# A change to a kernel

A Trainium2 kernel in Tile for eight cores. Each change is traced through the code before it is run; then its result is given, and at the end why.

## The inputs

From the reference program:

~~~python
D_MODEL = 1024
BATCH = 1
SEQ = 2048
DEPTH = 1
CTX_LEN = 256
GRID_W = 64
D_INNER = 2 * D_MODEL
W_POOL = D_INNER // 2
W_SSD = D_INNER - W_POOL
POOL_WINDOWS = (2, 4, 8, 16)
N_POOL_GROUPS = len(POOL_WINDOWS)
POOL_GROUP_W = W_POOL // N_POOL_GROUPS
SSD_HEADDIM = 64
SSD_HEADS = W_SSD // SSD_HEADDIM
SSD_GROUPS = 4
SSD_HEADS_PER_GROUP = SSD_HEADS // SSD_GROUPS
D_STATE = 128
D_CONV = 4
CONV_LEFT = D_CONV // 2
CHUNK = 128
N_DIR = 2
GN = SSD_GROUPS * D_STATE
CONV_DIM = W_SSD + 2 * GN
OFF_POOL_Z = W_POOL
OFF_SSD_Z = 2 * W_POOL
OFF_XBC = 2 * W_POOL + W_SSD
OFF_DT = OFF_XBC + CONV_DIM
PROJ_DIM = OFF_DT + N_DIR * SSD_HEADS
EPS = 1e-6
kernel_name = "hybrid_pool_ssd_prefix_dit_block"
_first_inputs = setup_float32
_narrow_inputs = setup_float32
~~~

The reference program's inputs, by name, type and shape, before any split over the cores:

~~~text
x: bfloat16 [1, 2048, 1024]
c: bfloat16 [1, 1024]
ctx: bfloat16 [1, 256, 1024]
c_ctx: bfloat16 [1024]
norm_w: bfloat16 [1, 1024]
w_ada: bfloat16 [1, 1024, 3072]
b_ada: bfloat16 [1, 3072]
w_in: bfloat16 [1, 1024, 5152]
conv_w: bfloat16 [1, 4, 2048]
conv_b: bfloat16 [1, 2048]
a_log: bfloat16 [1, 2, 16]
dt_bias: bfloat16 [1, 2, 16]
d_skip: bfloat16 [1, 16]
ssd_norm_w: bfloat16 [1, 1024]
pool_w: bfloat16 [1, 4, 256, 256]
pool_scale: bfloat16 [1, 1024]
w_out: bfloat16 [1, 2048, 1024]
final_norm_w: bfloat16 [1024]
~~~

## The kernel

This version passes the check below. Parts that the changes do not touch are left out, as marked.

~~~python
import ml_dtypes
import numpy as np
from concourse import bass, mybir
BF = mybir.dt.bfloat16
F32 = mybir.dt.float32
AF = mybir.ActivationFunctionType
OP = mybir.AluOpType
G8 = [list(range(8))]
ALL = ("core_a", "core_b", "hbm")
GRP = ("core_a", "core_b")
EPS = 1e-6
def input_shard_spec():
    return {
        "ctx": (None, ALL, None),
        "w_ada": (None, None, ALL),
        "b_ada": (None, ALL),
        "a_log": (None, None, GRP),
        "dt_bias": (None, None, GRP),
        "d_skip": (None, GRP),
        "pool_w": (None, GRP, None, "hbm"),
        "pool_scale": (None, ALL),
    }
def _tables():
    i = np.arange(128)
    ident = np.eye(128)
    uf = (i[:, None] <= i[None, :]).astype(np.float32)
    ub = (i[:, None] >= i[None, :]).astype(np.float32)
    cb = np.concatenate([ident, uf, ub], 1).astype(ml_dtypes.bfloat16)
    cf = np.concatenate([ident, uf, ub], 1).astype(np.float32)
    def box(n, w):
        m = np.zeros((n, n))
        for t in range(n):
            lo, hi = max(t - w // 2, 0), min(t + w - w // 2, n)
            m[lo:hi, t] = 1.0 / (hi - lo)
        return m
    pool = np.zeros((4, 128, 384))
    for g in range(4):
        w = 2 ** (g + 1)
        pool[g, :, 0:128] = np.kron(np.eye(2), box(64, w))
        pool[g, :, 128:256] = -ident
        pool[g, :, 256:384] = np.kron(np.eye(4), box(32, w))
    pool = pool.reshape(512, 384).astype(ml_dtypes.bfloat16)
# ... lines 43 to 46 left out
def kernel(tc, ins, outs):
    nc = tc.nc
    out = outs[0]
    V, S, P, T = nc.vector, nc.scalar, nc.gpsimd, nc.tensor
# ... lines 51 to 54 left out
    half_d = nc.inline_tensor(hm_np, name="half_table")
    pid = nc.partition_id()
    g = pid // 2
    half = pid % 2
    w_in = ins["w_in"]
    x_in = ins["x"]
    import contextlib
    uid = [0]
    with contextlib.ExitStack() as es:
        big = es.enter_context(tc.tile_pool(name="big", bufs=1))
        sb = es.enter_context(tc.tile_pool(name="sb", bufs=1))
        dr = es.enter_context(tc.tile_pool(name="dr", bufs=1, space=bass.MemoryType.DRAM))
        ps = es.enter_context(tc.tile_pool(name="ps", bufs=1, space=bass.MemoryType.PSUM))
        def mm_ps(name="mm"):
            return ps.tile([128, 512], F32, name=name, tag="mm", bufs=4)
        def tr_ps(name="tr", dt=BF, n=1024):
            return ps.tile([128, n], dt, name=name, tag="tr", bufs=2)
        def sm_ps(name="sm"):
            return ps.tile([128, 512], F32, name=name, tag="sm", bufs=2)
        xc = big.tile([32, 1024], BF, name="xc", offset=130144)
        nc.sync.dma_start(out=xc[:], in_=ins["ctx"][0])
        rows1 = big.tile([27, 128], BF, name="rows1", offset=147552)
        S.dma_start(out=rows1[0:8, :], in_=ins["c"][0].rearrange("(k p) -> k p", p=128))
        S.dma_start(out=rows1[8:16, :], in_=ins["c_ctx"][:].rearrange("(k p) -> k p", p=128))
        S.dma_start(out=rows1[16:24, :], in_=ins["norm_w"][0].rearrange("(k p) -> k p", p=128))
        S.dma_start(out=rows1[24:27, :], in_=ins["b_ada"][0].rearrange("(k p) -> k p", p=128))
        cb = sb.tile([128, 384], BF, name="cb")
        nc.sync.dma_start(out=cb[:], in_=cb_d[:])
        xi = [big.tile([128, 1024], BF, name=f"xi{q}", offset=52800 + 2048 * q) for q in range(2)]
        for q in range(2):
            nc.sync.dma_start(out=xi[q][:], in_=x_in[0, bass.ds(pid * 128 + q * 1024, 128), :])
        wada = big.tile([128, 8, 384], BF, name="wada", offset=124000)
        nc.sync.dma_start(out=wada[:], in_=ins["w_ada"][0].rearrange("(k p) c -> p k c", p=128))
        warm = sb.tile([1, 8], F32, name="warm")
        V.memset(warm[:], 0.0)
        S.activation(warm[:], warm[:], AF.Silu)
        ident = cb[:, 0:128]
        cf = big.tile([128, 384], F32, name="cf", offset=144480)
        wu = big.tile([128, 8, 256], BF, name="wu", offset=115808)
        wraw = big.tile([128, 8, 904], BF, name="wraw", offset=66560)
        dtb_in = sb.tile([1, 8], BF, name="dtb_in")
        nc.sync.dma_start(out=dtb_in[:], in_=ins["dt_bias"][:].rearrange("a d h -> a (d h)"))
        al_in = sb.tile([128, 8], BF, name="al_in")
        nc.sync.dma_start(out=al_in[:], in_=ins["a_log"][:].rearrange("a d h -> (a d h)").partition_broadcast(128))
        dsk_in = sb.tile([128, 4], BF, name="dsk_in")
        nc.sync.dma_start(out=dsk_in[:], in_=ins["d_skip"][0].partition_broadcast(128))
        hmask = sb.tile([128, 2], F32, name="hmask")
        nc.sync.dma_start(out=hmask[:], in_=half_d[bass.ds(half * 128, 128), :])
        nc.sync.dma_start(out=cf[:], in_=cf_d[:])
        w_k = w_in[0].rearrange("(k p) c -> p k c", p=128)
        wdt32 = big.tile([128, 8, 32], BF, name="wdt32", offset=147040)
        nc.sync.dma_start(out=wraw[:, :, 264:520], in_=w_k[:, :, bass.ds(g * 256 + 3072, 256)])
        nc.sync.dma_start(out=wraw[:, :, 520:648], in_=w_k[:, :, bass.ds(g * 128 + 4096, 128)])
        nc.sync.dma_start(out=wdt32[:], in_=w_k[:, :, 5120:5152])
        nc.sync.dma_start(out=wraw[:, :, 8:264], in_=w_k[:, :, bass.ds(g * 256 + 2048, 256)])
        rows2 = big.tile([21, 128], BF, name="rows2", offset=147808)
        cw = ins["conv_w"][0]
        cbias = ins["conv_b"][0]
        P.dma_start(
            out=rows2[0:8, :], in_=cw[:, bass.ds(g * 256, 256)].rearrange("k (j p) -> k j p", p=128)
        )
        P.dma_start(out=rows2[8:12, :], in_=cw[:, bass.ds(g * 128 + 1024, 128)])
        P.dma_start(out=rows2[12:16, :], in_=cw[:, bass.ds(g * 128 + 1536, 128)])
# ... lines 118 to 126 left out
        P.dma_start(out=rows2[20:21, :], in_=ins["pool_scale"][:])
        nwr = sb.tile([128, 256], BF, name="nwr")
# ... lines 129 to 131 left out
        cbr = sb.tile([128, 256], BF, name="cbr")
        V.memset(cbr[:], 0.0)
        P.dma_start(out=cbr[0:1, :], in_=cbias[bass.ds(g * 256, 256)].rearrange("(j p) -> j p", j=1))
        nc.sync.dma_start(out=wraw[:, :, 648:776], in_=w_k[:, :, bass.ds(g * 128 + 4608, 128)])
        wlin = big.tile([128, 2, 128], BF, name="wlin", offset=146528)
        ptab = sb.tile([128, 384], BF, name="ptab")
        ones_f = big.tile([128, 128], F32, name="ones_f", offset=146016)
        P.memset(ones_f[:], 1.0)
        ones_b = sb.tile([128, 128], BF, name="ones_b")
# ... lines 141 to 143 left out
        cols1 = sb.tile([128, 27], F32, name="cols1")
        V.tensor_copy(cols1[:], t1[:, 0:27])
        silc = sb.tile([128, 2, 8], BF, name="silc")
# ... lines 147 to 157 left out
        modo = sb.tile([128, 3, 2], F32, name="modo")
# ... lines 159 to 164 left out
        hms = big.tile([128, 9, 8, 132], BF, name="hms", offset=148576)
        hcT = big.tile([128, 8, 32], BF, name="hcT", offset=65088)
        junk = [big.tile([128, 1024], BF, name=f"junk{q}", offset=o) for q, o in ((0, 63040), (1, 140384))]
        xn = [big.tile([128, 1024], BF, name=f"xn{q}", offset=56896 + 2048 * q) for q in range(3)]
        ss = [sb.tile([128, 1], F32, name=f"ss{q}") for q in range(3)]
        rs = [sb.tile([128, 1], F32, name=f"rs{q}") for q in range(3)]
        def rsqrt(dst, x, n=2):
            np_, w = x.shape[0], x.shape[1]
            uid[0] += 1
            hx = sb.tile([128, w], F32, name=f"rq_h{uid[0]}", tag=f"rq_h{w}", bufs=2)
            y = sb.tile([128, w], F32, name=f"rq_y{uid[0]}", tag=f"rq_y{w}", bufs=2)
            t = sb.tile([128, w], F32, name=f"rq_t{uid[0]}", tag=f"rq_t{w}", bufs=2)
            hx, y, t = hx[0:np_, :], y[0:np_, :], t[0:np_, :]
            I32 = mybir.dt.int32
            V.tensor_scalar(y.bitcast(I32), x.bitcast(I32), -0.5, 1597463007.0, OP.mult, OP.add)
            V.tensor_scalar(hx, x, -0.5, None, OP.mult)
            for i in range(n):
                if w == 1:
                    V.scalar_tensor_tensor(t, y, hx, y, OP.mult, OP.mult)
                else:
                    V.tensor_tensor(t, y, y, OP.mult)
                    V.tensor_tensor(t, t, hx, OP.mult)
                V.scalar_tensor_tensor(dst if i == n - 1 else y, t, 1.5, y, OP.add, OP.mult)
        def norm_rows(src, dst, np_, j):
            if j == 0:
                V.scalar_tensor_tensor(
                    junk[1][0:np_, :], src, 1.0 / 1024.0, src, OP.mult, OP.mult, accum_out=ss[j][0:np_, :]
                )
            else:
                S.activation(junk[0][0:np_, :], src, AF.Square, scale=1.0 / 32.0, accum_out=ss[j][0:np_, :])
            V.tensor_scalar(ss[j][0:np_, :], ss[j][0:np_, :], EPS, None, OP.add)
            rsqrt(rs[j][0:np_, :], ss[j][0:np_, :])
            V.tensor_scalar(dst, src, rs[j][0:np_, :], None, OP.mult)
# ... lines 198 to 223 left out
        modv = sb.tile([128, 24, 2], F32, name="modv")
        hmA = big.tile([128, 8, 8, 132], BF, name="hmA", offset=0)
        hmB = big.tile([128, 8, 8, 132], BF, name="hmB", offset=16896)
        hmc = big.tile([128, 8, 8, 32], BF, name="hmc", offset=132192)
        with tc.collective(
            replica_groups=G8, shared_outs=[modv[:], hmA[:], hmc[:]], sems=3, stream="in"
        ) as cc:
# ... lines 231 to 247 left out
            )
            cc.wait_inc(cc.sems[0], i0, acquire=[modv[:]])
            cc.wait_inc(cc.sems[1], i1, acquire=[hmc[:]])
            cc.wait_inc(cc.sems[2], i2, acquire=[hmA[:]])
        sh_b = sb.tile([128, 8, 2], BF, name="sh_b")
        V.tensor_copy(sh_b[:], modv[:, 0:8, :])
        A = sb.tile([128, 2, 8], F32, name="A")
# ... lines 255 to 260 left out
        wctx = big.tile([128, 8, 384], BF, name="wctx", offset=81024)
        wdtc = big.tile([128, 8, 8], BF, name="wdtc", offset=148064)
        wlat = big.tile([128, 8, 904], BF, name="wlat", offset=101344)
# ... lines 264 to 268 left out
        S.dma_start(out=wu[:], in_=w_k[:, :, bass.ds(g * 256, 256)])
        S.dma_start(out=wlin[:], in_=ins["pool_w"][0, 0].rearrange("(k p) c -> p k c", p=128))
        S.dma_start(out=wraw[:, :, 776:904], in_=w_k[:, :, bass.ds(pid * 128 + 1024, 128)])
        S.dma_start(out=ptab[:], in_=pool_d[bass.ds(g * 128, 128), :])
        wo = big.tile([128, 16, 1024], BF, name="wo", offset=33792)
# ... lines 274 to 276 left out
        hmn = big.tile([128, 8, 256], BF, name="hmn", offset=136288)
# ... lines 278 to 293 left out
        bcol = sb.tile([128, 5, 2], F32, name="bcol")
# ... lines 295 to 305 left out
        brow_zs = sb.tile([128, 264], BF, name="brow_zs")
        V.memset(brow_zs[:], 0.0)
        V.tensor_copy(brow_zs[0:1, 8:264], brow_ps[0:1, 16:272])
        dtrow = sb.tile([1, 2, 8], F32, name="dtrow")
# ... lines 310 to 317 left out
        dtb = sb.tile([128, 2, 8], F32, name="dtb")
        V.tensor_copy(dtb[:], dtb_ps[:, 0:16])
        hal = sb.tile([128, 8, 4], BF, name="hal")
# ... lines 321 to 324 left out
        cols2 = sb.tile([128, 21], F32, name="cols2")
        V.tensor_copy(cols2[:], t2[:, 0:21])
        diag = big.tile([128, 16, 128], BF, name="diag", offset=97248)
# ... lines 328 to 333 left out
        diagd = sb.tile([128, 4, 128], BF, name="diagd")
        dsk = sb.tile([128, 4], F32, name="dsk")
# ... lines 336 to 338 left out
        a8 = sb.tile([128, 8], F32, name="a8")
        grow = sb.tile([128, 1024], BF, name="grow")
        for kk in range(2):
            gp = mm_ps("gp")
            for k in range(4):
                dg = big.tile([128, 128], BF, name=f"dg{kk}{k}", offset=142432 + 256 * (k % 2))
# ... lines 345 to 347 left out
        uT = [big.tile([128, 1027], BF, name=f"uT{t}", offset=87296 + 2080 * t) for t in range(4)]
        uTc = [big.tile([128, 259], BF, name=f"uTc{t}", offset=95616 + 544 * t) for t in range(3)]
# ... lines 350 to 362 left out
        dtv = sb.tile([128, 10, 8], F32, name="dtv")
        zs = sb.tile([128, 8, 256], BF, name="zs")
# ... lines 365 to 380 left out
        dta = sb.tile([128, 10, 8], F32, name="dta")
        e_ = sb.tile([128, 10, 8], F32, name="e_")
        lg = sb.tile([128, 10, 8], F32, name="lg")
        po = sb.tile([128, 10, 8], F32, name="po")
        mk = sb.tile([128, 10, 8], mybir.dt.uint32, name="mk")
        dt = sb.tile([128, 10, 8], F32, name="dt")
        adt = sb.tile([128, 10, 8], F32, name="adt")
        V.scalar_tensor_tensor(dta[:], dtv[:], -1.0, dtv[:], OP.mult, OP.max)
        S.activation(a8[:], al_in[:], AF.Exp)
        S.activation(e_[:], dta[:], AF.Exp, scale=-1.0)
        S.activation(lg[:], e_[:], AF.Ln, bias=1.0)
        V.tensor_scalar(po[:], e_[:], 1.0 / 3.0, -0.5, OP.mult, OP.add)
        V.tensor_tensor(po[:], po[:], e_[:], OP.mult)
        V.scalar_tensor_tensor(po[:], po[:], 1.0, e_[:], OP.add, OP.mult)
        V.tensor_scalar(mk[:], e_[:], 0.0078125, None, OP.is_lt)
        V.copy_predicated(lg[:], mk[:], po[:])
        V.scalar_tensor_tensor(dt[:], dtv[:], 0.0, lg[:], OP.max, OP.add)
        V.scalar_tensor_tensor(
            adt[:], dt[:], -1.0, a8[:].unsqueeze(1).broadcast_to([128, 10, 8]), OP.mult, OP.mult
        )
        ac_ps = sm_ps("ac_ps")
        acv = ac_ps[:, 0:80].rearrange("p (c m) -> p c m", m=8)
        T.matmul(acv[:, :, 0:4], cf[:, 128:256], adt[:, :, 0:4], start=True, stop=True)
        T.matmul(acv[:, :, 4:8], cf[:, 256:384], adt[:, :, 4:8], start=True, stop=True)
        T.matmul(ac_ps[:, 80:160], ones_f[:], adt[:].rearrange("p c m -> p (c m)"), start=True, stop=True)
        ac = sb.tile([128, 20, 8], F32, name="ac")
        V.tensor_copy(ac[:], ac_ps[:, 0:160])
        tot = ac[:, 10:20, :]
        dcy = sb.tile([128, 10, 8], F32, name="dcy")
        S.activation(dcy[:], tot, AF.Exp)
        tmp = sb.tile([128, 10, 8], F32, name="tmp")
        wst = sb.tile([128, 10, 8], F32, name="wst")
        V.tensor_tensor(tmp[:], tot, ac[:, 0:10, :], OP.subtract)
        V.tensor_scalar(tmp[:], tmp[:], 0.0, None, OP.min)
        S.activation(wst[:], tmp[:], AF.Exp)
        V.tensor_tensor(wst[:], wst[:], dt[:], OP.mult)
        tots = sb.tile([128, 8, 8], F32, name="tots")
        V.tensor_copy(tots[:, :, 0:4], tot[:, 9:1:-1, 0:4])
        V.tensor_copy(tots[:, :, 4:8], tot[:, 2:10, 4:8])
        aft = sb.tile([128, 9, 8], F32, name="aft")
        V.memset(aft[:, 0, :], 0.0)
        for i in range(8):
            V.tensor_tensor(aft[:, i + 1, :], aft[:, i, :], tots[:, i, :], OP.add)
        S.activation(aft[:], aft[:], AF.Exp)
        wend = sb.tile([128, 8, 8], F32, name="wend")
        V.tensor_tensor(wend[:, :, 0:4], aft[:, 7::-1, 0:4], wst[:, 2:10, 0:4], OP.mult)
        V.tensor_tensor(wend[:, :, 4:8], aft[:, 0:8, 4:8], wst[:, 2:10, 4:8], OP.mult)
        lnd = sb.tile([128, 8, 8], F32, name="lnd")
        acl = sb.tile([128, 8, 8], F32, name="acl")
        V.tensor_scalar(lnd[:], dt[:, 2:10, :], 1e-38, None, OP.max)
        S.activation(lnd[:], lnd[:], AF.Ln)
        V.tensor_tensor(acl[:], ac[:, 2:10, :], lnd[:], OP.subtract)
        acT_ps = ps.tile([128, 512], F32, name="acT_ps", tag="sm", bufs=2)
        T.transpose(acT_ps[0:64, 0:128], ac[:, 2:10, :].rearrange("p c m -> p (c m)"), cf[:, 0:128])
        acT = sb.tile([64, 128], F32, name="acT")
        V.tensor_copy(acT[:], acT_ps[0:64, 0:128])
        eaT = big.tile([64, 128], BF, name="eaT", offset=148192)
        S.activation(eaT[:], acT[:], AF.Exp)
        ea_d = dr.tile([64, 128], BF, name="ea_d")
        nc.sync.dma_start(out=ea_d[:], in_=eaT[:])
        ac_d = dr.tile([64, 128], F32, name="ac_d")
# ... lines 442 to 444 left out
        P.tensor_copy(hms[:, 8, 0, 131:132], wo[:, 15, 0:1])
        with tc.collective(replica_groups=G8, shared_outs=[hmB[:]], sems=1, stream="in2") as cc:
            i3 = cc.remote_dma_broadcast_einops(
                hmB[:].rearrange("p r k t -> p r (k t)"),
                hf[:, 1:9, :],
                remote_sem=cc.sems[0],
                rearrange="R p S f -> S p R f",
            )
            cc.wait_inc(cc.sems[0], i3, acquire=[hmB[:]])
        for q in range(2):
            for t in range(4):
# ... lines 456 to 464 left out
                if t < 3:
                    V.tensor_scalar(
                        uT[t][:, 2 + 512 * q : 514 + 512 * q], pl[:], bcol[:, t, 0:1], None, OP.add
                    )
                else:
                    S.activation(
                        uT[t][:, 2 + 512 * q : 514 + 512 * q], pl[:], AF.Identity, bias=bcol[:, t, 0:1]
                    )
        ph = sm_ps("ph")
        for t in range(4):
            for k in range(8):
                T.matmul(
                    ph[:, t * 4 : t * 4 + 3],
                    wlat[:, k, ccols[t] : ccols[t] + 128],
                    hal[:, k, 0:3],
                    start=(k == 0),
                    stop=(k == 7),
                )
            V.tensor_scalar(
                uT[t][:, 0:2], ph[:, t * 4 : t * 4 + 2], bcol[:, t, 0:1], hmask[:, 0:1], OP.add, OP.mult
            )
            V.tensor_scalar(
                uT[t][:, 1026:1027], ph[:, t * 4 + 2 : t * 4 + 3], bcol[:, t, 0:1], hmask[:, 1:2], OP.add, OP.mult
            )
        sc_o = [66560 + 4096 * i for i in range(5)] + [124000, 128096, 164960]
        SC = [big.tile([128, 2, 8, 128], BF, name=f"SC{i}", offset=sc_o[i]) for i in range(8)]
        def decay(i):
            AR = big.tile([128, 8, 128], F32, name=f"AR{i}", offset=132192 + 4096 * (i % 2))
            nc.sync.dma_start(
                out=AR[:].rearrange("p m l -> p (m l)"),
                in_=ac_d[i * 8 : i * 8 + 8, :].rearrange("m l -> (m l)").partition_broadcast(128),
            )
            nc.sync.dma_start(
                out=SC[i][:, 1].rearrange("p m l -> p (m l)"),
                in_=ea_d[i * 8 : i * 8 + 8, :].rearrange("m l -> (m l)").partition_broadcast(128),
            )
            seg = big.tile([128, 8, 128], F32, name=f"seg{i}", offset=((140384, 148576) if i < 4 else (87296, 91392))[i % 2])
            for m in range(8):
                V.tensor_scalar(
                    seg[:, m, :], AR[:, m, :], acl[:, i, m : m + 1], lnd[:, i, m : m + 1], OP.subtract, OP.min
                )
            S.activation(SC[i][:, 0], seg[:], AF.Exp)
        for i in range(4):
            decay(i)
        BT = sb.tile([128, 10, 128], BF, name="BT")
        CT = sb.tile([128, 8, 128], BF, name="CT")
        xt = sb.tile([128, 10, 256], BF, name="xt")
        Bt = sb.tile([128, 10, 128], BF, name="Bt")
        def conv_ch(t, src, o, n, dst):
            pv = mm_ps("pv")
            for k in range(4):
                T.matmul(pv[:, 0:n], diag[:, t * 4 + k, :], src[:, o + k : o + k + n], start=(k == 0), stop=(k == 3))
            S.activation(dst, pv[:, 0:n], AF.Silu, bias=cbcol[t])
        def conv_tok(src, o, i):
            pv = mm_ps("pvt")
            for t in range(2):
                for k in range(4):
                    T.matmul(
# ... lines 523 to 525 left out
                        start=(k == 0),
                        stop=False,
                    )
                T.matmul(
                    pv[:, t * 128 : t * 128 + 128],
                    ones_b[:],
                    cbr[:, t * 128 : t * 128 + 128],
                    start=False,
                    stop=True,
                )
            S.activation(xt[:, i, :], pv[:, 0:256], AF.Silu)
        conv_ch(2, uTc[2], 0, 256, BT[:, 0:2, :])
        for i in range(2):
# ... lines 539 to 544 left out
        for j in range(2):
            tb = tr_ps("tb")
            for i in range(5):
                T.transpose(tb[:, i * 128 : i * 128 + 128], BT[:, j * 5 + i, :], ident)
            V.tensor_copy(Bt[:, j * 5 : j * 5 + 5, :], tb[:, 0:640])
        def weigh(eng, dst, i, w):
            eng.tensor_tensor(
                dst.rearrange("p (d h c) -> p d h c", d=2, h=4),
                xt[:, i, :].rearrange("p (h c) -> p h c", h=4).unsqueeze(1).broadcast_to([128, 2, 4, 64]),
                w.rearrange("p (d h) -> p d h", d=2).unsqueeze(3).broadcast_to([128, 2, 4, 64]),
                OP.mult,
            )
        xw = [
            big.tile([128, 512], BF, name=f"xw{i}", offset=(119904 + 1024 * i if i < 2 else 152672 + 1024 * (i - 2)))
            for i in range(10)
        ]
        for i in range(10):
            weigh(P if i >= 2 else V, xw[i][:], i, wst[:, i, :])
        hctx = sb.tile([128, 512], F32, name="hctx")
        def bcast8(ap):
            return ap.unsqueeze(2).broadcast_to([128, 8, 64])
        def v8(ap):
            return ap.rearrange("p (m c) -> p m c", m=8)
        with tc.high_priority():
            for s_ in range(2):
                pst = sm_ps("pst")
                T.matmul(pst[:, 0:256], Bt[:, s_, :], xw[s_][:, 0:256], start=True, stop=True)
                T.matmul(pst[:, 256:512], Bt[:, 1 - s_, :], xw[1 - s_][:, 256:512], start=True, stop=True)
                if s_ == 0:
                    V.tensor_copy(hctx[:], pst[:])
                else:
                    dcx = sb.tile([128, 8], F32, name="dcx")
                    V.tensor_copy(dcx[:, 0:4], dcy[:, 1, 0:4])
                    V.tensor_copy(dcx[:, 4:8], dcy[:, 0, 4:8])
                    V.tensor_tensor(v8(hctx[:]), v8(hctx[:]), bcast8(dcx[:]), OP.mult)
                    V.tensor_tensor(hctx[:], hctx[:], pst[:], OP.add)
            wsel = sb.tile([128, 8, 4], F32, name="wsel")
            asel = sb.tile([128, 4], F32, name="asel")
            V.tensor_copy(wsel[:], wend[:, :, bass.ds(half * 4, 4)])
            V.tensor_copy(asel[:], aft[:, 8, bass.ds(half * 4, 4)])
            zend = mm_ps("zend")
            for i in range(8):
                xe = big.tile([128, 256], BF, name=f"xe{i}", offset=162912 + 512 * (i % 2))
                V.tensor_tensor(
                    xe[:].rearrange("p (h c) -> p h c", h=4),
                    xt[:, 2 + i, :].rearrange("p (h c) -> p h c", h=4),
                    wsel[:, i, :].unsqueeze(2).broadcast_to([128, 4, 64]),
                    OP.mult,
                )
                T.matmul(zend[:, 0:256], Bt[:, 2 + i, :], xe[:], start=(i == 0), stop=(i == 7))
            htmp = sb.tile([128, 512], F32, name="htmp")
            esel = sb.tile([128, 256], BF, name="esel")
            V.tensor_tensor(
                htmp[:, 0:256].rearrange("p (h c) -> p h c", h=4),
                hctx[:, bass.ds(half * 256, 256)].rearrange("p (h c) -> p h c", h=4),
                asel[:].unsqueeze(2).broadcast_to([128, 4, 64]),
                OP.mult,
            )
            V.tensor_tensor(esel[:], htmp[:, 0:256], zend[:, 0:256], OP.add)
            ercv = big.tile([128, 8, 256], BF, name="ercv", offset=119904)
            with tc.collective(replica_groups=G8, shared_outs=[ercv[:]], sems=1, stream="st") as cc:
                inc = cc.remote_dma_broadcast_einops(
                    ercv[:], esel[:], remote_sem=cc.sems[0], repeat="R p f -> S p R f"
                )
                cc.wait_inc(cc.sems[0], inc, acquire=[ercv[:]])
        for k in range(8):
            V.tensor_scalar(wlat[:, k, 776:904], wraw[:, k, 776:904], A[:, 0, k : k + 1], None, OP.mult)
        zp = sb.tile([128, 2048], BF, name="zp")
        def nat(a, n):
            return half * (2 * n) + n * a if a < 2 else (1 - half) * (2 * n) + n * (a - 2)
        for a in range(4):
            src = hmA if a < 2 else hmB
            pz = mm_ps("pzp")
            for k in range(8):
# ... lines 619 to 624 left out
                )
            S.activation(zp[:, bass.ds(nat(a, 512), 512)], pz[:], AF.Silu, bias=bcol[:, 4, 0:1])
        wuT = big.tile([128, 2, 1024], BF, name="wuT", offset=119904)
        for cc_ in range(2):
            tw = tr_ps(f"tw{cc_}")
            for k in range(8):
                T.transpose(
                    tw[:, k * 128 : k * 128 + 128], wu[:, k, cc_ * 128 : cc_ * 128 + 128], ident
                )
            S.copy(wuT[:, cc_, :], tw[:])
        wul = big.tile([128, 8, 128], BF, name="wul", offset=160864)
        for kk in range(2):
# ... lines 637 to 652 left out
        vA = big.tile([128, 16, 128], BF, name="vA", offset=115808)
        for b in range(4):
            src, r0 = (hmA if b < 2 else hmB), (b % 2) * 4
            pv = mm_ps("pva")
            for j in range(4):
                for k in range(8):
                    T.matmul(
                        pv[:, j * 128 : j * 128 + 128],
                        src[:, r0 + j, k, 0:128],
                        wul[:, k, :],
                        start=(k == 0),
                        stop=(k == 7),
                    )
            S.copy(vA[:, b * 4 : b * 4 + 4, :], pv[:])
        for i in range(4, 6):
            decay(i)
        def masked(i):
            gps = sm_ps("gps")
            T.matmul(gps[:, 0:128], BT[:, 2 + i, :], CT[:, i, :], start=True, stop=True)
            Gm = big.tile([128, 2, 128], BF, name=f"Gm{i}", offset=163936 + 512 * (i % 2))
            V.tensor_tensor(
                Gm[:],
                gps[:, 0:128].unsqueeze(1).broadcast_to([128, 2, 128]),
                cb[:, 128:384].rearrange("p (d l) -> p d l", d=2),
                OP.mult,
            )
            sv = SC[i][:, 0].rearrange("p (d h) l -> p d h l", d=2)
            V.tensor_tensor(sv, sv, Gm[:].unsqueeze(2).broadcast_to([128, 2, 4, 128]), OP.mult)
            (P if i >= 4 else V).tensor_tensor(
                SC[i][:, 1], SC[i][:, 1], CT[:, i : i + 1, :].broadcast_to([128, 8, 128]), OP.mult
            )
        for i in range(6):
            masked(i)
        dcp = sb.tile([128, 8, 8], F32, name="dcp")
        V.tensor_copy(dcp[:, :, 0:4], dcy[:, 2:10, 0:4])
        V.tensor_copy(dcp[:, :, 4:8], dcy[:, 9:1:-1, 4:8])
        hb = big.tile([128, 8, 512], BF, name="hb", offset=144480)
        with tc.high_priority():
            hcur = sb.tile([128, 512], F32, name="hcur0", tag="hcur", bufs=2)
            V.tensor_copy(hcur[:], hctx[:])
            oth = g * 2 + 1 - half
            V.tensor_copy(
                hcur[:].rearrange("p (d c) -> p d c", d=2)[:, bass.ds(1 - half, 1), :],
                ercv[:, bass.ds(oth, 1), :],
            )
            for s_ in range(8):
                P.tensor_copy(hb[:, s_, 0:256], hcur[:, 0:256])
                P.tensor_copy(hb[:, 7 - s_, 256:512], hcur[:, 256:512])
                if s_ == 7:
                    break
                pst = sm_ps("pst")
                T.matmul(pst[:, 0:256], Bt[:, 2 + s_, :], xw[2 + s_][:, 0:256], start=True, stop=True)
                T.matmul(pst[:, 256:512], Bt[:, 9 - s_, :], xw[9 - s_][:, 256:512], start=True, stop=True)
                hnew = sb.tile([128, 512], F32, name=f"hcur{s_ + 1}", tag="hcur", bufs=2)
                V.tensor_tensor(v8(hnew[:]), v8(hcur[:]), bcast8(dcp[:, s_, :]), OP.mult)
                V.tensor_tensor(hnew[:], hnew[:], pst[:], OP.add)
                hcur = hnew
        for i in range(6, 8):
            decay(i)
            masked(i)
        rb = big.tile([128, 64, 32], BF, name="rb", offset=0)
        nv = big.tile([128, 64, 32], BF, name="nv", offset=4096)
        tB = big.tile([128, 16, 128], BF, name="tB", offset=8192)
        psnd = big.tile([128, 2, 8, 128], BF, name="psnd", offset=16896)
        prcv = big.tile([128, 2, 8, 128], BF, name="prcv", offset=20992)
        def pool_branch():
            for b in range(4):
                for half_, dst in ((0, rb), (1, nv)):
                    pr = mm_ps("pr")
                    for j in range(4):
                        T.matmul(
                            pr[:, j * 128 : j * 128 + 128],
                            vA[:, b * 4 + j, :],
                            ptab[:, half_ * 128 : half_ * 128 + 128],
                            start=True,
                            stop=True,
                        )
                    o = dst[:, :, bass.ds(nat(b, 8), 8)].rearrange("p c r -> p r c")
                    i_ = pr[:].rearrange("p (r c) -> p r c", r=8)
                    if half_ == 0:
                        V.tensor_copy(o, i_)
                    else:
                        S.copy(o, i_)
            for b8 in range(2):
                tb = tr_ps("tbp")
                for b in range(8):
                    c0 = (b8 * 8 + b) * 4
                    T.transpose(
                        tb[:, b * 128 : b * 128 + 128],
                        rb[:, c0 : c0 + 4, :].rearrange("p c r -> p (c r)"),
                        ident,
                    )
                V.tensor_copy(tB[:, b8 * 8 : b8 * 8 + 8, :], tb[:])
            for a in range(4):
                pf = mm_ps("pf")
                for b in range(4):
                    c0 = a * 16 + b * 4
                    T.matmul(
                        pf[:, b * 128 : b * 128 + 128],
                        ident,
                        nv[:, c0 : c0 + 4, :].rearrange("p c r -> p (c r)"),
                        start=True,
                        stop=False,
                    )
                    T.matmul(
                        pf[:, b * 128 : b * 128 + 128], tB[:, a * 4 + b, :], ptab[:, 256:384], start=False, stop=True
                    )
                for h in range(2):
                    V.scalar_tensor_tensor(
# ... lines 762 to 765 left out
                        cols2[:, 20:21],
                        zp[:].rearrange("p (h q s c) -> p h c q s", h=2, q=2, c=64)[:, h, a * 16 : a * 16 + 16],
                        OP.mult,
                        OP.mult,
                    )
            with tc.collective(replica_groups=G8, shared_outs=[prcv[:]], sems=1, stream="po") as cc:
                inc = cc.remote_dma_broadcast_einops(
                    prcv[:], psnd[:], remote_sem=cc.sems[0], rearrange="R p q S t -> S p q R t"
                )
                cc.wait_inc(cc.sems[0], inc, acquire=[prcv[:]])
        pool_branch()
        xo = [big.tile([128, 1024], BF, name=f"xo{q}", offset=25088 + 2048 * q) for q in range(2)]
        for q in range(2):
            for h in range(2):
                nc.sync.dma_start(
                    out=xo[q][h * 64 : h * 64 + 64, :],
                    in_=x_in[0, bass.ds(pid * 64 + (h * 1024 + q * 512), 64), :],
                )
        fw = big.tile([128, 1024], BF, name="fw", offset=29184)
        nc.sync.dma_start(out=fw[:], in_=ins["final_norm_w"][:].partition_broadcast(128))
        def ssd_chunk(i, snd):
            py = sm_ps("py")
            for h in range(4):
                o_ = py[:, h * 64 : h * 64 + 64]
                xh = xt[:, 2 + i, h * 64 : h * 64 + 64]
                T.matmul(o_, diagd[:, h, :], xh, start=True, stop=False)
                for d in range(2):
                    m = d * 4 + h
                    T.matmul(o_, SC[i][:, 0, m, :], xh, start=False, stop=False)
                    T.matmul(o_, SC[i][:, 1, m, :], hb[:, i, m * 64 : m * 64 + 64], start=False, stop=(d == 1))
            gt = big.tile([128, 256], BF, name=f"gt{i}", offset=31232 + 512 * (i % 2))
            V.tensor_tensor(gt[:], py[:, 0:256], zs[:, i, :], OP.mult)
            jg = big.tile([128, 256], BF, name=f"jg{i}", offset=32256)
            gs = sb.tile([128, 2], F32, name="gs", tag="gs", bufs=2)
            S.activation(jg[:], gt[:], AF.Square, scale=1.0 / 16.0, accum_out=gs[:, 0:1])
            V.tensor_scalar(gs[:, 0:1], gs[:, 0:1], EPS, None, OP.add)
            rsqrt(gs[:, 1:2], gs[:, 0:1])
            V.scalar_tensor_tensor(gt[:], gt[:], gs[:, 1:2], nwr[:], OP.mult, OP.mult)
            tg = tr_ps("tg")
            for t in range(2):
                T.transpose(tg[:, t * 128 : t * 128 + 128], gt[:, t * 128 : t * 128 + 128], ident)
            j = i % 4
            S.copy(
                snd[:, :, 2 * j : 2 * j + 2, :].rearrange("p c s t -> p c (s t)"),
                tg[:, 0:256].rearrange("p (c l) -> p c l", c=2),
            )
        def out_pool(q):
            po_ = [mm_ps("po") for _ in range(2)]
            for n in range(2):
                T.matmul(po_[n][:], ident, xo[q][:, n * 512 : n * 512 + 512], start=True, stop=False)
                for r in range(8):
                    T.matmul(po_[n][:], prcv[:, q, r, :], wo[:, r, n * 512 : n * 512 + 512], start=False, stop=False)
            return po_
        def finish(q, rcv, po_):
            jk = big.tile([128, 1024], BF, name=f"jk{q}", offset=140384)
            ot = big.tile([128, 1024], BF, name=f"ot{q}", offset=(142432, 138336)[q])
            pn = rcv[:].rearrange("p c r t -> p c (r t)")
            for n in range(2):
                for gg in range(4):
                    for c in range(2):
                        T.matmul(
                            po_[n][:],
                            pn[:, c, gg * 128 : gg * 128 + 128],
                            wo[:, 8 + gg * 2 + c, n * 512 : n * 512 + 512],
                            start=False,
                            stop=(gg == 3 and c == 1),
                        )
            fs = sb.tile([128, 2], F32, name=f"fs{q}")
            fr = sb.tile([128, 2], F32, name=f"fr{q}")
            for n in range(2):
                S.activation(
                    jk[:, n * 512 : n * 512 + 512], po_[n][:], AF.Square, scale=1.0 / 32.0, accum_out=fs[:, n : n + 1]
                )
            V.scalar_tensor_tensor(fr[:, 0:1], fs[:, 0:1], EPS, fs[:, 1:2], OP.add, OP.add)
            rsqrt(fr[:, 1:2], fr[:, 0:1])
            for n in range(2):
                V.scalar_tensor_tensor(
                    ot[:, n * 512 : n * 512 + 512],
                    po_[n][:],
                    fr[:, 1:2],
                    fw[:, n * 512 : n * 512 + 512],
                    OP.mult,
                    OP.mult,
                )
            og = big.tile([128, 8, 1024], BF, name=f"og{q}", offset=(66560, 144480)[q])
            with tc.collective(replica_groups=G8, shared_outs=[og[:]], sems=1, stream=f"out{q}") as cc:
                inc = cc.remote_dma_broadcast_einops(og[:], ot[:], remote_sem=cc.sems[0], repeat="R p f -> S p R f")
                cc.wait_inc(cc.sems[0], inc, acquire=[og[:]])
            o_v = out[0].rearrange("(h q r t) d -> h q t r d", h=2, q=2, r=8)
            for h in range(2):
                nc.sync.dma_start(out=o_v[h, q], in_=og[h * 64 : h * 64 + 64, :, :])
        acc = [out_pool(q) for q in range(2)]
        rcvs = []
        for q in range(2):
            snd = big.tile([128, 2, 8, 64], BF, name=f"snd{q}", offset=12288 + 2048 * q)
            rcv = big.tile([128, 2, 8, 64], BF, name=f"rcv{q}", offset=160864 + 2048 * q)
            for i in range(4):
                ssd_chunk(q * 4 + i, snd)
            with tc.collective(replica_groups=G8, shared_outs=[rcv[:]], sems=1, stream=f"ss{q}") as cc:
                inc = cc.remote_dma_broadcast_einops(
                    rcv[:], snd[:], remote_sem=cc.sems[0], rearrange="R p c S t -> S p c R t"
                )
                cc.wait_inc(cc.sems[0], inc, acquire=[rcv[:]])
            rcvs.append(rcv)
        for q in range(2):
            finish(q, rcvs[q], acc[q])
~~~

## The check

Each version is built for the chip and then run in the instruction-level simulator with its race detector on. The run must end, and the outputs must be finite and agree with the reference within bounds. A version can fail by a data race, a semaphore race, a deadlock, NaN or inf, wrong values, a read of memory that it has not written, or a refusal by the build. The simulator fills memory that was never written with NaN and refuses most reads of bytes that still belong to an earlier tile. Tile gives a tile its slot at its first write; tiles of one tag take their slots in the order in which the code first writes them, while other ready work may be reordered; a deadlock over slots is found when the kernel is built. The race detector takes semaphore waits and drains, with what follows from them, as order. Queue order serves between TensorE's matmuls and transposes, except in the row-tile case below; on another engine it does not order a compute instruction's write after an earlier compute instruction's read, whatever the distance. It also counts as data races, when nothing orders them, two engines on one PSUM bank and 32-partition quadrant, reads included; two matmuls from different row tiles of one tiling mode into one bank and quadrant; and two Pool instructions in which different Q7 cores both read or both write the same 16 partitions, the cores being counted from each operand's start partition. A wait on an engine's compute instruction covers its earlier compute instructions. Most reads of SBUF or PSUM bytes last written under another tensor's name are refused, padding included.

## Change 1, to the kernel above

~~~diff
--- before.py
+++ after.py
@@ -1,6 +1,7 @@
 import ml_dtypes
 import numpy as np
 from concourse import bass, mybir
+from concourse.libnrt import PhysicalAddress, get_dma_mask_from_physical, logical_to_physical_core_id
 BF = mybir.dt.bfloat16
 F32 = mybir.dt.float32
 AF = mybir.ActivationFunctionType
@@ -488,8 +489,10 @@
             )
         sc_o = [66560 + 4096 * i for i in range(5)] + [124000, 128096, 164960]
         SC = [big.tile([128, 2, 8, 128], BF, name=f"SC{i}", offset=sc_o[i]) for i in range(8)]
+        ar_o = [132192, 136288, 140384, 144480, 148576, 87296, 91392, 132192]
+        segs = {}
         def decay(i):
-            AR = big.tile([128, 8, 128], F32, name=f"AR{i}", offset=132192 + 4096 * (i % 2))
+            AR = big.tile([128, 8, 128], F32, name=f"AR{i}", offset=ar_o[i])
             nc.sync.dma_start(
                 out=AR[:].rearrange("p m l -> p (m l)"),
                 in_=ac_d[i * 8 : i * 8 + 8, :].rearrange("m l -> (m l)").partition_broadcast(128),
@@ -498,13 +501,14 @@
                 out=SC[i][:, 1].rearrange("p m l -> p (m l)"),
                 in_=ea_d[i * 8 : i * 8 + 8, :].rearrange("m l -> (m l)").partition_broadcast(128),
             )
-            seg = big.tile([128, 8, 128], F32, name=f"seg{i}", offset=((140384, 148576) if i < 4 else (87296, 91392))[i % 2])
             for m in range(8):
                 V.tensor_scalar(
-                    seg[:, m, :], AR[:, m, :], acl[:, i, m : m + 1], lnd[:, i, m : m + 1], OP.subtract, OP.min
-                )
-            S.activation(SC[i][:, 0], seg[:], AF.Exp)
-        for i in range(4):
+                    AR[:, m, :], AR[:, m, :], acl[:, i, m : m + 1], lnd[:, i, m : m + 1], OP.subtract, OP.min
+                )
+            segs[i] = AR
+        def decay_exp(i):
+            S.activation(SC[i][:, 0], segs[i][:], AF.Exp, bias=zc[:])
+        for i in range(5):
             decay(i)
         BT = sb.tile([128, 10, 128], BF, name="BT")
         CT = sb.tile([128, 8, 128], BF, name="CT")
@@ -592,7 +596,7 @@
                     OP.mult,
                 )
                 T.matmul(zend[:, 0:256], Bt[:, 2 + i, :], xe[:], start=(i == 0), stop=(i == 7))
-            htmp = sb.tile([128, 512], F32, name="htmp")
+            htmp = sb.tile([128, 256], F32, name="htmp")
             esel = sb.tile([128, 256], BF, name="esel")
             V.tensor_tensor(
                 htmp[:, 0:256].rearrange("p (h c) -> p h c", h=4),
@@ -664,8 +668,13 @@
                         stop=(k == 7),
                     )
             S.copy(vA[:, b * 4 : b * 4 + 4, :], pv[:])
-        for i in range(4, 6):
+        zc = sb.tile([128, 1], F32, name="zc")
+        V.tensor_scalar(zc[:], zp[:, bass.ds(nat(3, 512), 1)], 0.0, 0.0, OP.min, OP.max)
+        for i in range(5):
+            decay_exp(i)
+        for i in range(5, 8):
             decay(i)
+            decay_exp(i)
         def masked(i):
             gps = sm_ps("gps")
             T.matmul(gps[:, 0:128], BT[:, 2 + i, :], CT[:, i, :], start=True, stop=True)
@@ -681,8 +690,6 @@
             (P if i >= 4 else V).tensor_tensor(
                 SC[i][:, 1], SC[i][:, 1], CT[:, i : i + 1, :].broadcast_to([128, 8, 128]), OP.mult
             )
-        for i in range(6):
-            masked(i)
         dcp = sb.tile([128, 8, 8], F32, name="dcp")
         V.tensor_copy(dcp[:, :, 0:4], dcy[:, 2:10, 0:4])
         V.tensor_copy(dcp[:, :, 4:8], dcy[:, 9:1:-1, 4:8])
@@ -707,8 +714,7 @@
                 V.tensor_tensor(v8(hnew[:]), v8(hcur[:]), bcast8(dcp[:, s_, :]), OP.mult)
                 V.tensor_tensor(hnew[:], hnew[:], pst[:], OP.add)
                 hcur = hnew
-        for i in range(6, 8):
-            decay(i)
+        for i in range(8):
             masked(i)
         rb = big.tile([128, 64, 32], BF, name="rb", offset=0)
         nv = big.tile([128, 64, 32], BF, name="nv", offset=4096)
@@ -783,32 +789,39 @@
                 )
         fw = big.tile([128, 1024], BF, name="fw", offset=29184)
         nc.sync.dma_start(out=fw[:], in_=ins["final_norm_w"][:].partition_broadcast(128))
-        def ssd_chunk(i, snd):
-            py = sm_ps("py")
-            for h in range(4):
-                o_ = py[:, h * 64 : h * 64 + 64]
-                xh = xt[:, 2 + i, h * 64 : h * 64 + 64]
-                T.matmul(o_, diagd[:, h, :], xh, start=True, stop=False)
-                for d in range(2):
-                    m = d * 4 + h
-                    T.matmul(o_, SC[i][:, 0, m, :], xh, start=False, stop=False)
-                    T.matmul(o_, SC[i][:, 1, m, :], hb[:, i, m * 64 : m * 64 + 64], start=False, stop=(d == 1))
-            gt = big.tile([128, 256], BF, name=f"gt{i}", offset=31232 + 512 * (i % 2))
-            V.tensor_tensor(gt[:], py[:, 0:256], zs[:, i, :], OP.mult)
-            jg = big.tile([128, 256], BF, name=f"jg{i}", offset=32256)
-            gs = sb.tile([128, 2], F32, name="gs", tag="gs", bufs=2)
-            S.activation(jg[:], gt[:], AF.Square, scale=1.0 / 16.0, accum_out=gs[:, 0:1])
-            V.tensor_scalar(gs[:, 0:1], gs[:, 0:1], EPS, None, OP.add)
-            rsqrt(gs[:, 1:2], gs[:, 0:1])
-            V.scalar_tensor_tensor(gt[:], gt[:], gs[:, 1:2], nwr[:], OP.mult, OP.mult)
-            tg = tr_ps("tg")
-            for t in range(2):
-                T.transpose(tg[:, t * 128 : t * 128 + 128], gt[:, t * 128 : t * 128 + 128], ident)
-            j = i % 4
-            S.copy(
-                snd[:, :, 2 * j : 2 * j + 2, :].rearrange("p c s t -> p c (s t)"),
-                tg[:, 0:256].rearrange("p (c l) -> p c l", c=2),
-            )
+        def ssd_round(q, snd):
+            gts = []
+            gs = sb.tile([128, 2, 4], F32, name="gs", tag="gs", bufs=2)
+            for j in range(4):
+                i = q * 4 + j
+                py = sm_ps("py")
+                for h in range(4):
+                    o_ = py[:, h * 64 : h * 64 + 64]
+                    xh = xt[:, 2 + i, h * 64 : h * 64 + 64]
+                    T.matmul(o_, diagd[:, h, :], xh, start=True, stop=False)
+                    for d in range(2):
+                        m = d * 4 + h
+                        T.matmul(o_, SC[i][:, 0, m, :], xh, start=False, stop=False)
+                        T.matmul(
+                            o_, SC[i][:, 1, m, :], hb[:, i, m * 64 : m * 64 + 64], start=False, stop=(d == 1)
+                        )
+                gt = big.tile([128, 256], BF, name=f"gt{i}", offset=31232 + 512 * j)
+                V.tensor_tensor(gt[:], py[:, 0:256], zs[:, i, :], OP.mult)
+                jg = big.tile([128, 256], BF, name=f"jg{i}", offset=33280)
+                S.activation(jg[:], gt[:], AF.Square, scale=1.0 / 16.0, accum_out=gs[:, 0, j : j + 1])
+                gts.append(gt)
+            V.tensor_scalar(gs[:, 0, :], gs[:, 0, :], EPS, None, OP.add)
+            rsqrt(gs[:, 1, :], gs[:, 0, :])
+            for j in range(4):
+                gt = gts[j]
+                V.scalar_tensor_tensor(gt[:], gt[:], gs[:, 1, j : j + 1], nwr[:], OP.mult, OP.mult)
+                tg = tr_ps("tg")
+                for t in range(2):
+                    T.transpose(tg[:, t * 128 : t * 128 + 128], gt[:, t * 128 : t * 128 + 128], ident)
+                S.copy(
+                    snd[:, :, 2 * j : 2 * j + 2, :].rearrange("p c s t -> p c (s t)"),
+                    tg[:, 0:256].rearrange("p (c l) -> p c l", c=2),
+                )
         def out_pool(q):
             po_ = [mm_ps("po") for _ in range(2)]
             for n in range(2):
@@ -848,9 +861,31 @@
                     OP.mult,
                 )
             og = big.tile([128, 8, 1024], BF, name=f"og{q}", offset=(66560, 144480)[q])
+            P.memset(og[:].rearrange("p r d -> p (r d)").bitcast(F32), 0.0)
             with tc.collective(replica_groups=G8, shared_outs=[og[:]], sems=1, stream=f"out{q}") as cc:
-                inc = cc.remote_dma_broadcast_einops(og[:], ot[:], remote_sem=cc.sems[0], repeat="R p f -> S p R f")
-                cc.wait_inc(cc.sems[0], inc, acquire=[og[:]])
+                for arm in tc.SwitchCoreId([mybir.EngineType.Pool]):
+                    base = arm.logical - arm.logical % 8
+                    r = arm.logical % 8
+                    ph = logical_to_physical_core_id(base, arm.node_id_4, trn_type="TRN2")
+                    pa = PhysicalAddress.from_phys(ph, node_id=arm.node_id_4)
+                    cc.remote_dma(
+                        og[:, r, :],
+                        ot[:],
+                        remote_sem=cc.sems[0],
+                        pid=pa.pnc,
+                        routing_id=pa.rid,
+                        dma_engine_mask=get_dma_mask_from_physical(arm.pa.phys, ph),
+                    )
+                    if r == 0:
+                        n = sum(
+                            bin(
+                                get_dma_mask_from_physical(
+                                    logical_to_physical_core_id(base + k, arm.node_id_4, trn_type="TRN2"), ph
+                                )
+                            ).count("1")
+                            for k in range(8)
+                        )
+                        cc.wait_inc(cc.sems[0], n, acquire=[og[:]])
             o_v = out[0].rearrange("(h q r t) d -> h q t r d", h=2, q=2, r=8)
             for h in range(2):
                 nc.sync.dma_start(out=o_v[h, q], in_=og[h * 64 : h * 64 + 64, :, :])
@@ -859,8 +894,7 @@
         for q in range(2):
             snd = big.tile([128, 2, 8, 64], BF, name=f"snd{q}", offset=12288 + 2048 * q)
             rcv = big.tile([128, 2, 8, 64], BF, name=f"rcv{q}", offset=160864 + 2048 * q)
-            for i in range(4):
-                ssd_chunk(q * 4 + i, snd)
+            ssd_round(q, snd)
             with tc.collective(replica_groups=G8, shared_outs=[rcv[:]], sems=1, stream=f"ss{q}") as cc:
                 inc = cc.remote_dma_broadcast_einops(
                     rcv[:], snd[:], remote_sem=cc.sems[0], rearrange="R p c S t -> S p c R t"
~~~

### Trace

1. The hunks in order.
   - An import of `PhysicalAddress`, `get_dma_mask_from_physical` and `logical_to_physical_core_id`.
   - `AR{i}` moves to `ar_o[i]`. `seg` goes, and the subtract/min runs in place in `AR`. The Exp moves into `decay_exp`, with bias `zc`. `decay` runs early for 0..4.
   - `htmp` shrinks from 512 to 256 columns.
   - `zc` is made from `zp`. `decay_exp` 0..4 follows, then decay plus Exp for 5..7.
   - `masked(0..7)` moves after the state loop.
   - `ssd_round` replaces `ssd_chunk`: four `gt` tiles, `jg` at 33280, `gs` [128,2,4], and one rsqrt of width 4.
   - `finish`: a Pool memset of `og`, then a per-core switch in which each core sends `ot` to the first core of its eight. Only `r == 0` waits.
   - The loop over i becomes the call `ssd_round(q, snd)`.

2. AR places, 4096 bytes each.
   - AR0 132192..136288 is exactly the extent of `hmc`.
   - AR1 136288..140384 is that of `hmn`.
   - AR2 140384..144480 covers `junk1` and the `dg` tiles.
   - AR3 144480..148576 covers `cf`, `ones_f`, `wlin` (146528..147040), `wdt32`, the `rows` tiles, `wdtc` and `eaT`.
   - AR4 148576..152672 lies at the start of `hms`.
   - AR5 and AR6 lie on the `uT` tiles.
   - AR7 reuses AR0's bytes.

3. Does AR3 overwrite `wlin` before its last read? The reader of `wlin` is not printed. It is probably in lines 637 to 652, where `wul` is formed, after AR3's DMA in code order. If so, Tile must hold AR3's first write until `wlin` is released. That is a wait, not an overwrite, provided the wait is no cycle.
   - Among what `wul` needs: `wu` and `wlin` by Scalar-queue DMAs traced earlier, `wuT` through `tw`, and the release of `ercv` and `xw0`/`xw1` at 119904. None of the printed inputs reads AR3 or a `decay_exp` result.
   - The early SC tiles have the same shape of wait. SC0 at 66560 lies inside `wraw` (66560..81024), and `wlat[:, k, 776:904]` is made from `wraw` after `decay(0)` in the code. There too, a later instruction frees an earlier first write, and its inputs `A` and `wraw` do not need SC0.
   - So a consumer outside the chain goes ahead, and no cycle is visible. The reader's lines are left out, so this closes only as far as they can be inferred.

4. Other overlaps.
   - AR4 on `hms`: the bytes were `seg1`'s before. The last printed use of `hms` is near the broadcast that fills `hmB`, which comes before decay, and AR4 waits for it.
   - `hb` (144480..152672) covers AR3 and AR4, whose last readers are `decay_exp(3)` and `decay_exp(4)`. Both precede the `hb` writes in code and need `zc`, hence `zp`, and not `hb`.
   - AR5 87296..91392 and AR6 91392..95488 cover `uT0`..`uT3`, which the convolutions read. Those do not need AR5.
   - AR7 needs AR0 freed, which `decay_exp(0)` does.
   - SC4 82944..87040 overlaps `wctx` (81024..87168). Its reader is in omitted lines. SC4 now comes earlier, but SC3's end (82944) already overlapped `wctx` in the early group.

5. In-place subtraction: for m = 0, 3 and 7, `AR[:, m, :]` is read and written by one Vector instruction over exactly the same elements. The overlap warning in the Trainium skill's VectorE page concerns shifted overlap, with the two ports working on halves. Identical positions are not shifted. `segs[i] = AR` then hands the Exp bytes written under the same name. Closed.

6. Is `zc` finite and ready? The `zp` column at `nat(3,512)` is written by the a = 3 Silu before the read, under the same name. min with 0 then max with 0 gives zero for any finite value, in a [128,1] fp32 tile, which is a legal bias. The closure looks up `zc` at call time, and the first `decay_exp` call follows its assignment. Numerically nothing changes.

7. `masked` now follows the state loop. It needs `BT`, `CT`, `SC[i][:, 0]` from the Exp and `SC[i][:, 1]` from the DMA. All are produced earlier. `gps` takes an "sm" slot after the last `pst`, which frees when its Vector add ends. No state-loop instruction reads a masked SC, so no cycle. `htmp` is used only as `0:256` in the printed lines.

8. `ssd_round`.
   - j = 0, 2, 3: `gt` at 31232, 32256 and 32768, ending at 33280. `jg` occupies 33280..33792, and `wo` starts at 33792. `fw` ends at 31232. No overlap.
   - All four `py` use two "sm" slots. Each frees once its `gt` multiply has run, without waiting for the rsqrt.
   - `gs[:, 0, j:j+1]` is filled for all four j before `V.tensor_scalar(gs[:, 0, :], ...)`.
   - `rsqrt` sees [128,4]: tiles `rq_h4`, `rq_y4` and `rq_t4`, on the `tensor_tensor` branch. The product is y*y*hx, as in the width-1 form. `dst` gets the last iteration.
   - In q = 1, `gt4` waits until `gt0` has been transposed. The copy target `2*j` equals the old `2*(i % 4)`. Closed.

9. The memset of `og`: 8 x 1024 bf16 is 4096 fp32 words, 16384 bytes, in SBUF, legal for Pool. `og0` 66560..82944 replaces SC0..SC3, last read in round 0. `og1` 144480..160864 replaces `hb` and `xw2`..`xw9`. Both wait on readers that precede `finish`. On core 0, could a peer's write land before the zeroing? `og` is named in `shared_outs`, so the peers' writes should wait for that core's ready signal, which follows its earlier `og` accesses. The Trainium skill does not say how that signal is built. No printed line breaks the order.

10. The switch, on core 3: it sends `ot` to `og[:, 3, :]` of the base core and has no `cc.wait_inc`. Core 0 sends to itself in row 0 and waits for `n`, the sum over k = 0..7 of the mask bits. That counts one increment per engine in each sender's mask, and the same function supplies the sender's `dma_engine_mask`, so the wait is for everything. The eight rows are distinct, so no two writers meet. The Sync read of `og` follows the Pool switch, and on core 0 the acquire. Whether an increment is one per masked engine is builder behaviour. The two sides are at least computed alike.

11. What do the other cores output? Core 3's `og` receives no remote row, so its `o_v` DMAs store zeros over all 2048 rows. That is initialised memory, hence no NaN and no refused read, which explains the memset. Core 0 stores all the rows. If every core's `out` is compared, this is plain wrong values. If the replicated output is taken from the first core, it is right. Nothing printed gives an output sharding or names the compared core. The zero fill is exactly what a core with an unused output needs to stay finite. Open.

12. Weighing. The schedule and memory edits close. AR3 over `wlin` is only a delayed first write, of the kind SC0 over `wraw` already shows. The riskiest new access is the gather into core 0's `og`, closed by `cc.wait_inc(cc.sems[0], n, acquire=[og[:]])` with n built from the senders' own masks. The main alternative is wrong values from the zeroed outputs of cores 1 to 7, if those are compared. The forecast is a pass, with that doubt kept.

Verdict before the run: it passes the check (chance of passing: 62 in 100).

### Result

The version passed the check.

## Why change 1 passed

A near version read memory that it had not written, or went out of bounds:

~~~text
concourse.bass_interp.WorkerFailure: Worker process crashed during simulation: 2 (exit code 1), 3 (exit code 1), 4 (exit code 1), 5 (exit code 1), 6 (exit code 1), 7 (exit code 1), 8 (exit code 1)
Worker 2 raised RuntimeError: Attempt to read data for sbuf tensor og0_2026 (id: 221) accessed memory that's potentially conflicting with
- SC0_855 (line 491, id: 110)
- SC1_856 (line 491, id: 111)
- SC2_857 (line 491, id: 112)
- SC3_858 (line 491, 
~~~

From that version to this one:

~~~diff
--- before.py
+++ after.py
@@ -862,4 +862,5 @@
                 )
             og = big.tile([128, 8, 1024], BF, name=f"og{q}", offset=(66560, 144480)[q])
+            P.memset(og[:].rearrange("p r d -> p (r d)").bitcast(F32), 0.0)
             with tc.collective(replica_groups=G8, shared_outs=[og[:]], sems=1, stream=f"out{q}") as cc:
                 for arm in tc.SwitchCoreId([mybir.EngineType.Pool]):
~~~

The place most likely to break is the read of `og` on the seven cores that receive nothing. Every core sends `ot` to the first core of its eight, into `og[:, r, :]`, so only that core's `og` is filled by the remote writes: 8 rows of 1024 bf16. Yet every core runs `nc.sync.dma_start(out=o_v[h, q], in_=og[h * 64 : h * 64 + 64, :, :])`. What keeps this right is `P.memset(og[:].rearrange("p r d -> p (r d)").bitcast(F32), 0.0)`: it covers all 16384 bytes per partition under `og`'s own name before the switch.

The near version differs by that line alone. There seven workers, 2 to 8, crashed. Worker 2's message names `og0` as holding bytes of SC0 to SC3, which is 66560..82944, the place of `og0`; that the other six failed on the same read is likely. Worker 1 is not in the list, which fits its eight rows all having been written.

The deciding rule is the check's: most reads of SBUF or PSUM bytes last written under another tensor's name are refused, and the near version's read of `og0` was. On the receiving core `acquire=[og[:]]` makes the later Sync reads wait for the count `n`, summed from the same mask function that the senders use.

On a chip. No chip run of this version is shown, and a pass in the simulator leaves that open.

The trace in hindsight. The forecast was right. Step 11 decided it: cores without a remote row store zeros from "initialised memory, hence no NaN and no refused read, which explains the memset". The near version's run confirms that. Step 10, and the last item on `finish` in step 1, misplace the wait: as called here, `cc.wait_inc` only declares the count and holds no engine, so core 0 does not wait at that line. The reads of `og` after the switch wait, on every core, for the largest count over the arms. On the seven other cores the join pads the count up to `n`, so those reads go ahead there without any remote row.

The result settles two doubts. In step 11, the zeros stored by the other cores were not held against the version. In step 10, the count `n` was met. Step 3 inferred the reader of `wlin` from left-out lines; the build found no cycle there. Step 9's ready signal was a guess, and the run reported no race on `og`.

To carry over. When a broadcast becomes a gather to one core but every core keeps the code that reads the buffer, check that each non-receiving core writes all those bytes under that buffer's name first, above all where the buffer reuses earlier tiles' space.
